# A change to a kernel

A Trainium2 kernel in Tile. Each change is traced through the code before it is run; then its result is given, and at the end why.

## The inputs

From the reference program:

~~~python
D_MODEL = 1024
BATCH = 1
SEQ = 1024
DEPTH = 1
DEC_BATCH = 8
DEC_SEQ = 16
PAST_LEN = 1024
CHUNK = 64
HEAD_DIM = 64
N_HEADS = D_MODEL // HEAD_DIM
N_HEADS_SB = N_HEADS // 2
N_HEADS_CB = N_HEADS - N_HEADS_SB
W_SB = N_HEADS_SB * HEAD_DIM
W_CB = N_HEADS_CB * HEAD_DIM
MIX_WIDTH = W_SB + W_CB
BAND_CHUNKS = 8
BAND = BAND_CHUNKS * CHUNK
REL_MAX = 128
D_FF = -(-8 * D_MODEL // (3 * 256)) * 256
PLE_DIM = 256
QBLOCK = 128
EPS = 1e-6
kernel_name = "hymba_stickbreak_chunkband_stream_step"
_drawn_inputs = setup_inputs
def setup_inputs(seed: int = 0) -> dict:
    key = jax.random.key(seed)
    ks = jax.random.split(key, 24)
    n = jax.random.normal
    f = jnp.float32
    lb = min(BAND, PAST_LEN)
    return {
        "x_prompt": n(ks[0], (BATCH, SEQ, D_MODEL), f),
        "x_sample": n(ks[1], (DEC_BATCH, DEC_SEQ, D_MODEL), f),
        "p_prompt": n(ks[2], (DEPTH, BATCH, SEQ, PLE_DIM), f),
        "p_sample": n(ks[3], (DEPTH, DEC_BATCH, DEC_SEQ, PLE_DIM), f),
        "cache_sb_k": n(ks[4], (DEPTH, DEC_BATCH, PAST_LEN, N_HEADS_SB, HEAD_DIM), f),
        "cache_sb_v": n(ks[5], (DEPTH, DEC_BATCH, PAST_LEN, N_HEADS_SB, HEAD_DIM), f),
        "cache_cb_k": n(ks[6], (DEPTH, DEC_BATCH, lb, N_HEADS_CB, HEAD_DIM), f),
        "cache_cb_v": n(ks[7], (DEPTH, DEC_BATCH, lb, N_HEADS_CB, HEAD_DIM), f),
        "g_mix": 1.0 + 0.05 * n(ks[8], (DEPTH, D_MODEL), f),
        "w_in": n(ks[9], (DEPTH, D_MODEL, 3 * MIX_WIDTH), f) * D_MODEL ** -0.5,
        "rel_table": 0.5 * n(ks[10], (DEPTH, 2 * REL_MAX + 1, N_HEADS_CB), f),
        "g_out_sb": 1.0 + 0.05 * n(ks[11], (DEPTH, W_SB), f),
        "g_out_cb": 1.0 + 0.05 * n(ks[12], (DEPTH, W_CB), f),
        "w_out": n(ks[13], (DEPTH, MIX_WIDTH, D_MODEL), f) * MIX_WIDTH ** -0.5,
        "g_ffn": 1.0 + 0.05 * n(ks[14], (DEPTH, D_MODEL), f),
        "w_gate": n(ks[15], (DEPTH, D_MODEL, D_FF), f) * D_MODEL ** -0.5,
        "w_up": n(ks[16], (DEPTH, D_MODEL, D_FF), f) * D_MODEL ** -0.5,
        "w_down": n(ks[17], (DEPTH, D_FF, D_MODEL), f) * D_FF ** -0.5,
        "g_ple": 1.0 + 0.05 * n(ks[18], (DEPTH, D_MODEL), f),
        "w_ple_gate": n(ks[19], (DEPTH, D_MODEL, D_MODEL), f) * D_MODEL ** -0.5,
        "w_ple_proj": n(ks[20], (DEPTH, PLE_DIM, D_MODEL), f) * PLE_DIM ** -0.5,
        "g_final": 1.0 + 0.05 * n(ks[21], (D_MODEL,), f),
    }
def setup_inputs(seed=0):
    import zlib
    import numpy as np
    out = dict(_drawn_inputs(seed))
    spreads = {}
    factors = {'g_ple': 21.545}
    for name, (base, spread) in spreads.items():
        noise = np.random.default_rng([zlib.crc32(name.encode()), seed]).standard_normal(out[name].shape)
        drawn = base * np.exp(spread * noise) if base else spread * noise
        out[name] = __import__('jax').numpy.asarray(drawn.astype(out[name].dtype))
    for name, factor in factors.items():
        out[name] = (out[name] * factor).astype(out[name].dtype)
    return out
~~~

## The kernel

This version passes the check below.

~~~python
from contextlib import ExitStack
from itertools import zip_longest
import numpy as np
import concourse.bacc as _bacc
import concourse.bass as bass
import concourse.tile as tile
from concourse import mybir
from concourse._compat import with_exitstack
from concourse.bass_utils import run_bass_kernel_spmd as _run
from concourse.masks import make_identity
F32 = mybir.dt.float32
F32R = mybir.dt.float32r
BF16 = mybir.dt.bfloat16
AF = mybir.ActivationFunctionType
ALU = mybir.AluOpType
AX = mybir.AxisListType
PSUM = bass.MemoryType.PSUM
DRAM = bass.MemoryType.DRAM
P = 128
D = 1024
KT = 8
NP = 8
NT = 9
HD = 64
DFF = 2816
EPS = 1e-6
NEG = -1e30
def interleave(main, side, ratio):
    due = 0.0
    for _ in main:
        due += ratio
        while due >= 1.0:
            due -= 1.0
            if next(side, "end") == "end":
                due = float("-inf")
    for _ in side:
        pass
@with_exitstack
def tile_hymba_step(
    ctx: ExitStack,
    tc: tile.TileContext,
    x_prompt: bass.AP,
    x_sample: bass.AP,
    p_prompt: bass.AP,
    p_sample: bass.AP,
    cache_sb_k: bass.AP,
    cache_sb_v: bass.AP,
    cache_cb_k: bass.AP,
    cache_cb_v: bass.AP,
    g_mix: bass.AP,
    w_in: bass.AP,
    rel: bass.AP,
    rel_new: bass.AP,
    g_out_sb: bass.AP,
    g_out_cb: bass.AP,
    w_out: bass.AP,
    g_ffn: bass.AP,
    w_gate: bass.AP,
    w_up: bass.AP,
    w_down: bass.AP,
    g_ple: bass.AP,
    w_ple_gate: bass.AP,
    w_ple_proj: bass.AP,
    g_final: bass.AP,
    consts: bass.AP,
    y_prompt: bass.AP,
    y_sample: bass.AP,
    sb_k_p: bass.AP,
    sb_v_p: bass.AP,
    cb_k_p: bass.AP,
    cb_v_p: bass.AP,
    sb_k_s: bass.AP,
    sb_v_s: bass.AP,
    cb_k_s: bass.AP,
    cb_v_s: bass.AP,
):
    nc = tc.nc
    V, A, G, T = nc.vector, nc.scalar, nc.gpsimd, nc.tensor
    cst = ctx.enter_context(tc.tile_pool(name="cst", bufs=1))
    dram = ctx.enter_context(tc.tile_pool(name="dram", bufs=1, space=DRAM))
    ident = cst.tile([P, P], F32, name="ident")
    make_identity(nc, ident)
    identb = cst.tile([P, P], BF16, name="identb")
    V.tensor_copy(identb, ident)
    maskb = cst.tile([P, P], BF16, name="maskb")
    G.memset(maskb, 0.0)
    G.affine_select(out=maskb, in_=maskb, pattern=[[-1, P]], compare_op=ALU.is_ge, fill=NEG, base=-1,
                    channel_multiplier=1)
    nhalf = cst.tile([P, 16], F32, name="nhalf")
    V.memset(nhalf, -0.5)
    twice = cst.tile([P, HD], F32, name="twice")
    V.tensor_copy(twice[0:HD], ident[0:HD, 0:HD])
    V.tensor_copy(twice[HD:P], ident[HD:P, HD:P])
    g_out = cst.tile([P, KT], F32, name="g_out")
    zero = cst.tile([P, P], F32, name="zero")
    V.memset(zero, 0.0)
    x_tok = [x_prompt[0, t * P : (t + 1) * P, :] for t in range(NP)] + [x_sample.rearrange("b i d -> (b i) d")]
    p_tok = [p_prompt[0, 0, t * P : (t + 1) * P, :] for t in range(NP)] + [
        p_sample[0].rearrange("b i d -> (b i) d")
    ]
    y_tok = [y_prompt[0, t * P : (t + 1) * P, :] for t in range(NP)] + [y_sample.rearrange("b i d -> (b i) d")]
    def mm3(out, ah, al, bh, bl, start, stop):
        T.matmul(out, lhsT=ah, rhs=bh, start=start, stop=False)
        T.matmul(out, lhsT=ah, rhs=bl, start=False, stop=False)
        T.matmul(out, lhsT=al, rhs=bh, start=False, stop=stop)
    def sub(eng, out, a, hi):
        eng.tensor_tensor(out, a, hi.bitcast(F32), op=ALU.subtract)
    def rstd_of(pool, ss, n, scale, tag):
        r = pool.tile([P, n], F32, name="r_" + tag, tag="r_" + tag)
        V.tensor_scalar(r[:, :n], ss, scale, EPS, op0=ALU.mult, op1=ALU.add)
        G.tensor_tensor(r[:, :n], r[:, :n], nhalf[:, :n], op=ALU.pow)
        return r
    def load_row(pool, src, tag):
        t_ = pool.tile([P, D], F32, name="row_" + tag, tag=tag)
        nc.sync.dma_start(t_, src.broadcast_to([P, D]))
        return t_
    class Chunks:
        def __init__(self, pool, pre, width, raws, pairs):
            self.pool, self.pre, self.width, self.raws, self.pairs = pool, pre, width, raws, pairs
        def raw(self, src, k, n):
            r = self.pool.tile([P, self.width], F32, name=self.pre + "raw", tag=self.pre + "raw", bufs=self.raws)
            v = r[:, : k * n].rearrange("p (k n) -> p k n", k=k)
            nc.sync.dma_start(v, src)
            return v
        def pair(self, k, n):
            out = []
            for part in ("hi", "lo"):
                t_ = self.pool.tile([P, self.width], F32R, name=self.pre + part, tag=self.pre + part, bufs=self.pairs)
                out.append(t_[:, : k * n].rearrange("p (k n) -> p k n", k=k))
            return out
        def parts(self, v, k, n, cuts, eng=None):
            h, l = self.pair(k, n)
            s = k // cuts
            for i in range(cuts):
                o = slice(i * s, (i + 1) * s)
                A.copy(h[:, o], v[:, o])
                sub(eng or G, l[:, o], v[:, o], h[:, o])
            return h, l
        def load(self, src, k, n, cuts=2):
            return self.parts(self.raw(src, k, n), k, n, cuts)
    def cols(w, c, n=256):
        return w[:, c * n : (c + 1) * n].rearrange("(k p) c -> p k c", p=P)
    class Transposed:
        def __init__(self):
            self.t = [[[None, None] for g in range(3)] for n in "hl"]
        def add(self, pool, half, name):
            for n in range(2):
                for g in range(3):
                    self.t[n][g][half] = pool.tile([P, KT // 2, 384], F32R, name=f"{name}{'hl'[n]}{g}{half}")
        def rows(self, g, k):
            return [self.t[n][g][k // 4][:, k % 4] for n in range(2)]
        def tok(self, t, k):
            g, o = divmod(t, 3)
            return [v[:, o * P : (o + 1) * P] for v in self.rows(g, k)]
        def dst(self, t, half):
            g, o = divmod(t, 3)
            return [self.t[n][g][half][:, :, o * P : (o + 1) * P] for n in range(2)]
    def transposed(pst, h, hT, t):
        for half in range(2):
            dh, dl = hT.dst(t, half)
            pt = pst.tile([P, 512], F32, name="pt", tag="T")
            for j in range(4):
                c = (half * 4 + j) * P
                T.transpose(pt[:, j * P : (j + 1) * P], h[:, c : c + P], ident)
            pv = pt.rearrange("p (k n) -> p k n", k=4)
            A.copy(dh, pv)
            sub(V, dl, pv, dh)
    def normed(pool, x, g_row, t, bufs=2):
        h = pool.tile([P, D], F32, name="hrow", tag="hrow", bufs=bufs)
        ss = pool.tile([P, 1], F32, name="ss", tag="ss")
        A.activation(h, x, AF.Square, accum_out=ss)
        r = rstd_of(pool, ss, 1, 1.0 / D, "n")
        V.scalar_tensor_tensor(h, x, r[:, 0:1], g_row, op0=ALU.mult, op1=ALU.mult)
        return h
    qkT = [[[dram.tile([4, P, NT * P], F32, name=f"{nm}T{g}{n}") for n in "hl"] for nm in "qk"] for g in range(2)]
    vhl = [dram.tile([2, NT * P, 512], F32, name=f"v{g}") for g in range(2)]
    mixp = [dram.tile([NP * P, P], F32, name=f"mixp{i}") for i in range(8)]
    proj = dram.tile([NT * P, D], F32, name="proj")
    mixs = [dram.tile([8 * P, HD], F32, name=f"mixs{i}") for i in range(2)]
    kv_prompt = {(0, 1): sb_k_p, (0, 2): sb_v_p, (1, 1): cb_k_p, (1, 2): cb_v_p}
    kv_sample = {(0, 1): sb_k_s, (0, 2): sb_v_s, (1, 1): cb_k_s, (1, 2): cb_v_s}
    def qkv_group(grp, ch, hT, stg, pso, pst):
        def parts(n, src, scale=1.0):
            hl = [stg.tile([P, 384], F32R, name=f"st{x}", tag=f"st{x}")[:, :n] for x in "hl"]
            if scale == 1.0:
                A.copy(hl[0], src)
                sub(V, hl[1], src, hl[0])
            else:
                A.activation(hl[0], src, AF.Copy, scale=scale)
                V.scalar_tensor_tensor(hl[1], src, scale, hl[0].bitcast(F32), op0=ALU.mult, op1=ALU.subtract)
            return [x.bitcast(F32) for x in hl]
        def transposed_out(w, c, g, hl):
            for x in range(2):
                nc.sync.dma_start(qkT[grp][w][x][c, :, g * 384 : (g + 1) * 384], hl[x])
        order = [(w, c) for w in (0, 1, 2) for c in range(2)]
        for i, (w, c) in enumerate(order):
                if i == 0:
                    nxt = ch.load(cols(w_in[0], (grp * 3 + w) * 2 + c), KT, 256, 4)
                wh, wl = nxt
                if i + 1 < len(order):
                    w2, c2 = order[i + 1]
                    nxt = ch.load(cols(w_in[0], (grp * 3 + w2) * 2 + c2), KT, 256, 2)
                if w == 0:
                    for pr in range(2):
                        m = slice(pr * P, (pr + 1) * P)
                        for g in range(3):
                            ps = pso.tile([P, 384], F32, name="ps", tag="O")
                            for k in range(KT):
                                mm3(ps, wh[:, k, m], wl[:, k, m], *hT.rows(g, k), k == 0, k == KT - 1)
                            transposed_out(0, c * 2 + pr, g, parts(384, ps, HD**-0.5))
                            yield
                    continue
                for g in range(3):
                    st = stg.tile([P, 3, 256], F32, name="st", tag="st", bufs=2)
                    for o in range(3):
                        ps = pso.tile([P, 256], F32, name="ps", tag="O")
                        for k in range(KT):
                            mm3(ps, *hT.tok(g * 3 + o, k), wh[:, k], wl[:, k], k == 0, k == KT - 1)
                        (V.tensor_copy if o % 2 else A.copy)(st[:, o], ps)
                        if o < 2:
                            yield
                    if w == 1:
                        for pr in range(2):
                            pt = pst.tile([P, 384], F32, name="pt", tag="T")
                            for o in range(3):
                                T.transpose(pt[:, o * P : (o + 1) * P], st[:, o, pr * P : (pr + 1) * P], ident)
                            transposed_out(1, c * 2 + pr, g, parts(384, pt))
                    else:
                        sv = stg.tile([P, 12, 2, HD], F32R, name="sv", tag="sv", bufs=1)
                        flat = st.rearrange("p t (h d) -> p (t h) d", d=HD)
                        A.copy(sv[:, :, 0, :], flat)
                        sub(G, sv[:, :, 1, :], flat, sv[:, :, 0, :])
                        nc.sync.dma_start(
                            vhl[grp][c, g * 384 : (g + 1) * 384, :].rearrange("(t p) n -> p t n", p=P),
                            sv.bitcast(F32).rearrange("p (t h) x d -> p t (h x d)", t=3),
                        )
                    first = 4 if grp else 0
                    ts_ = [t for t in range(g * 3, g * 3 + 3) if first <= t < NP]
                    if ts_:
                        lo, hi = ts_[0], ts_[-1] + 1
                        nc.sync.dma_start(
                            kv_prompt[grp, w][0, 0, (lo - first) * P : (hi - first) * P, c * 4 : c * 4 + 4, :]
                            .rearrange("(t p) h d -> p t (h d)", p=P),
                            st[:, lo - g * 3 : hi - g * 3],
                        )
                    if g == 2:
                        nc.sync.dma_start(
                            kv_sample[grp, w][0, :, :, c * 4 : c * 4 + 4, :].rearrange("b i h d -> (b i) (h d)"),
                            st[:, 2],
                        )
                    yield
    def decode(ch, dk):
        sel = dk.tile([P, 2, P], F32, name="sel")
        nc.sync.dma_start(sel, consts[:, 0:256].rearrange("p (a b) -> p a b", a=2))
        causal = dk.tile([P, 16], F32, name="causal")
        nc.sync.dma_start(causal, consts[:, 256:272])
        bias = dk.tile([P, 528], F32, name="bias")
        nc.sync.dma_start(bias, rel_new)
        new = {}
        def sample(grp, what):
            if what == "v":
                t_ = dk.tile([P, 2, 4, 2, HD], F32R, name="sv")
                nc.sync.dma_start(t_.bitcast(F32).rearrange("p c h x d -> p c (h x d)"),
                                  vhl[grp][:, NP * P :, :].rearrange("c p n -> p c n"))
                new[grp, what] = [t_[:, :, :, x, :] for x in range(2)]
                return
            for x in range(2):
                t_ = dk.tile([P, 4, P], F32R, name=f"s{what}{x}", tag=f"s{what}{x}")
                nc.sync.dma_start(t_.bitcast(F32), qkT[grp]["qk".index(what)][x][:, :, NP * P :].rearrange("c p n -> p c n"))
                new.setdefault((grp, what), []).append(t_)
        for what in "qk":
            sample(0, what)
        qbd = []
        for i in range(2):
            pair = [dk.tile([P, 4, P], F32R, name=f"qbd{i}{j}") for j in range(2)]
            for t_ in pair:
                G.tensor_copy(t_, zero.unsqueeze(1).broadcast_to([P, 4, P]))
            qbd.append(pair)
        yield
        nkc = [4, 2]
        batch = [{"grp": grp, "b": b} for grp in range(2) for b in range(8)]
        seq = []
        for n in range(17):
            ks = [("k", n, c) for c in range(nkc[batch[n]["grp"]])] if n < 16 else []
            vs = [("v", n - 1, c) for c in range(nkc[batch[n - 1]["grp"]])] if n else []
            for pieces in zip_longest(ks, vs):
                seq += [x for x in pieces if x]
        raws, split = {}, {}
        def fetch(i):
            kind, n, c = seq[i]
            grp, b = batch[n]["grp"], batch[n]["b"]
            src = ((cache_sb_k, cache_cb_k) if kind == "k" else (cache_sb_v, cache_cb_v))[grp]
            src = src[0, b, c * 256 : (c + 1) * 256]
            raws[i] = ch.raw(src.rearrange("(n p) h d -> p n (h d)", p=P), 2, 512)
        def prepare(i):
            kind, n, c = seq[i]
            st, raw = batch[n], raws.pop(i)
            grp, b = st["grp"], st["b"]
            last = c == nkc[grp] - 1
            if kind == "v":
                h, l = ch.parts(raw, 2, 512, 1)
                own = [st["wn"]] if last else []
                split[i] = h, l, flip([st["w"][:, n * P : (n + 1) * P] for n in (2 * c, 2 * c + 1)] + own)
                return
            if c == 0:
                qT = new[grp, "q"]
                q = st["q"] = qbd[n % 2]
                for part in range(2):
                    for half in range(2):
                        s = slice(half * 64, half * 64 + 64)
                        flat = q[part].rearrange("p a b -> p (a b)")[s]
                        dst = bass.AP(
                            tensor=flat.tensor,
                            offset=flat[:, half * 16 : half * 16 + 1].offset,
                            ap=[flat.ap[0], [160, 4], [1, 16]],
                        )
                        G.tensor_copy(dst, qT[part][s, :, b * 16 : b * 16 + 16].bitcast(F32))
                st["w"] = dk.tile([P, nkc[grp] * 256 + 16], F32, name="wdec", tag="w", bufs=2)
                st["mx"] = None
            nk = 272 if last else 256
            kh, kl = ch.pair(4, nk)
            for m in range(2):
                pt = ps["d"].tile([P, 512], F32, name="pt", tag="T")
                for pr in range(4):
                    T.transpose(pt[:, pr * P : (pr + 1) * P], raw[:, m, pr * P : (pr + 1) * P], ident)
                pv = pt.rearrange("p (k n) -> p k n", k=4)
                A.copy(kh[:, :, m * P : (m + 1) * P], pv)
                sub(V, kl[:, :, m * P : (m + 1) * P], pv, kh[:, :, m * P : (m + 1) * P])
            if last:
                kT = new[grp, "k"]
                G.tensor_copy(kh[:, :, 256:272], kT[0][:, :, b * 16 : b * 16 + 16].bitcast(F32))
                G.tensor_copy(kl[:, :, 256:272], kT[1][:, :, b * 16 : b * 16 + 16].bitcast(F32))
                if n == 7:
                    sample(1, "q")
                    sample(1, "k")
            split[i] = kh, kl, None
        def flip(srcs):
            pt = ps["d"].tile([P, 512], F32, name="pt", tag="T")
            for i, src in enumerate(srcs):
                T.transpose(pt[:, i * P : (i + 1) * P], src, ident)
            wt = dk.tile([P, 3, 2, P], F32R, name="wt", tag="wt", bufs=2)[:, : len(srcs)]
            wv = wt.rearrange("p n q (h x i) -> p (n q h) x i", h=4, x=2)
            pv = pt[:, : len(srcs) * P].rearrange("p (m i) -> p m i", i=16)
            A.copy(wv[:, :, 0, :], pv)
            sub(V, wv[:, :, 1, :], pv, wv[:, :, 0, :])
            return wt
        def scores(st, c, kh, kl):
            grp = st["grp"]
            nk = 272 if c == nkc[grp] - 1 else 256
            q, w = st["q"], st["w"][:, c * 256 : c * 256 + nk]
            sc = ps["s"].tile([P, 512], F32, name="sdec", tag="S")[:, :nk]
            for pr in range(4):
                mm3(sc, q[0][:, pr], q[1][:, pr], kh[:, pr], kl[:, pr], pr == 0, pr == 3)
            if grp == 0:
                A.activation(w, sc, AF.Sigmoid)
            else:
                mx = dk.tile([P, 1], F32, name="mx", tag="mx", bufs=4)
                V.tensor_tensor_reduce(w, sc, bias[:, c * 256 : c * 256 + nk], 1.0,
                                       -3e38 if st["mx"] is None else st["mx"], ALU.add, ALU.max, accum_out=mx)
                st["mx"] = mx
        def weights(st):
            n_old = nkc[st["grp"]] * 256
            n_all = n_old + 16
            if st["grp"] == 0:
                w = st["w"]
                G.tensor_tensor(w[:, n_old:], w[:, n_old:], causal, op=ALU.mult)
                keep = dk.tile([P, n_all], F32, name="keep", tag="keep", bufs=1)
                G.tensor_scalar(keep, w, -1.0, 1.0, op0=ALU.mult, op1=ALU.add)
                rev = keep[:, ::-1]
                V.tensor_tensor_scan(rev, rev, zero[:, 0:1].to_broadcast([P, n_all]), 1.0, op0=ALU.mult, op1=ALU.add)
                V.tensor_tensor(w[:, : n_all - 1], w[:, : n_all - 1], keep[:, 1:], op=ALU.mult)
                st["rs"] = None
            else:
                w, mx = st["w"], st["mx"]
                sm = dk.tile([P, 1], F32, name="sm", tag="sm", bufs=2)
                rs = dk.tile([P, 1], F32, name="rs", tag="rs", bufs=2)
                V.tensor_scalar(mx, mx, -1.0, None, op0=ALU.mult)
                A.activation(w, w, AF.Exp, bias=mx, accum_out=sm)
                V.reciprocal(rs, sm)
                st["rs"] = rs
            wn = dk.tile([P, P], F32, name="wn", tag="wn", bufs=2)
            G.tensor_copy(wn, zero[:, :P])
            b = st["b"]
            G.tensor_copy(wn[:, b * 16 : b * 16 + 16], st["w"][:, n_old:])
            st["wn"] = wn
        def outputs(st, c, vh, vl, wt):
            if c == 0:
                st["acc"] = ps["a"].tile([P, 2, 256], F32, name="acc", tag="A")
            acc, last = st["acc"], nkc[st["grp"]] - 1
            def add(wt_, vh_, vl_, first, last):
                for q in range(2):
                    s = wt_[:, q]
                    T.matmul(acc[:, q], lhsT=s, rhs=vh_[:, q], start=(first and q == 0), stop=False)
                    T.matmul(acc[:, q], lhsT=s, rhs=vl_[:, q], start=False, stop=(last and q == 1))
            for n in range(2):
                add(wt[:, n], *[v[:, n].rearrange("p (q c) -> p q c", q=2) for v in (vh, vl)], c == 0 and n == 0, False)
            if c == last:
                if st["b"] == 0:
                    sample(st["grp"], "v")
                add(wt[:, 2], *new[st["grp"], "v"], False, True)
        def finish(st):
            b, acc = st["b"], st["acc"]
            own = dk.tile([P, 2, 64], F32, name="own", tag="own", bufs=2)
            av = acc.rearrange("p q (h d) -> p q h d", h=4)
            for h in range(4):
                s = slice(h * 32, h * 32 + 32)
                (V.tensor_copy if h % 2 else A.copy)(own[s], av[s, :, h, :])
            po = ps["d"].tile([P, 64], F32, name="po", tag="T")
            for q in range(2):
                T.matmul(po, lhsT=sel[:, q], rhs=own[:, q], start=(q == 0), stop=(q == 1))
            ss = dk.tile([P, 1], F32, name="ssd", tag="ssd", bufs=2)
            on = dk.tile([P, 64], F32, name="on", tag="on", bufs=2)
            ow = dk.tile([P, 64], F32, name="ow", tag="ow", bufs=2)
            if st["rs"] is not None:
                V.tensor_scalar(on, po, st["rs"], None, op0=ALU.mult)
            else:
                V.tensor_copy(on, po)
            A.activation(ow, on, AF.Square, accum_out=ss)
            r = rstd_of(dk, ss, 1, 1.0 / HD, "d")
            V.tensor_scalar(ow, on, r[:, 0:1], None, op0=ALU.mult)
            nc.sync.dma_start(mixs[st["grp"]][b * P : (b + 1) * P, :], ow)
        fetch(0)
        fetch(1)
        prepare(0)
        for i, (kind, n, c) in enumerate(seq):
            if i + 2 < len(seq):
                fetch(i + 2)
            late = i + 1 < len(seq) and seq[i + 1][2] == 0 and kind == "k"
            if i + 1 < len(seq) and not late:
                prepare(i + 1)
            h, l, wt = split.pop(i)
            if kind == "k":
                scores(batch[n], c, h, l)
                if c == nkc[batch[n]["grp"]] - 1:
                    weights(batch[n])
            else:
                outputs(batch[n], c, h, l, wt)
                if c == nkc[batch[n]["grp"]] - 1:
                    finish(batch[n])
            if late:
                prepare(i + 1)
            yield
    def attention(ap_, ps, lag):
        def prepare(p8):
            grp, pr = divmod(p8, 4)
            st = {"pr": pr, "grp": grp}
            if grp:
                st["rs"] = ap_.tile([P, NP, 2], F32, name="rsum", tag="rsum", bufs=2)
            return st
        def head(st, hh):
            grp, pr = st["grp"], st["pr"]
            hs = slice(hh * 64, hh * 64 + 64)
            (qh, ql), (kh, kl) = [[qkT[grp][w][x][pr] for x in range(2)] for w in range(2)]
            hd = {}
            for nm, parts in (("qq", (ql, qh) if hh else (qh, ql)), ("kkh", (kh, kh))):
                t_ = ap_.tile([P, D], F32R, name=nm, tag=nm, bufs=2)
                for i in range(2):
                    nc.sync.dma_start(t_[i * 64 : i * 64 + 64].bitcast(F32), parts[i][hs, :D])
                hd[nm] = t_
            if hh == 0:
                st["kl"] = ap_.tile([P, D], F32R, name="kl", tag="kl", bufs=2)
                nc.sync.dma_start(st["kl"].bitcast(F32), kl[:, :D])
            hd["kl"], hd["qh"] = st["kl"][hs], hd["qq"][hs]
            vv = ap_.tile([P, NP, 2, HD], F32R, name="vv", tag="vv", bufs=2)
            hc = ((pr % 2) * 2 + hh) * P
            nc.sync.dma_start(
                vv.bitcast(F32).rearrange("p t x d -> p t (x d)"),
                vhl[grp][pr // 2, : NP * P, hc : hc + P].rearrange("(t p) n -> p t n", p=P),
            )
            hd["v"] = vv
            if st["grp"]:
                toep = ap_.tile([P, D], F32, name="toep", tag="keepa", bufs=3)[:, :640]
                nc.sync.dma_start(toep, rel[st["pr"] * 2 + hh])
                G.memset(toep[0:64, 576:640], NEG)
                G.memset(toep[64:128, 0:64], NEG)
                hd["toep"] = toep
            st[hh] = hd
        def scores(st, hh, t):
            grp, hd = st["grp"], st[hh]
            kb0 = max(0, t - 4) if grp else 0
            n = (t + 1 - kb0) * P
            w = ap_.tile([P, D], F32, name="w", tag="wa", bufs=lag + 1)[:, :n]
            cut = {5: 384, 6: 512, 7: 512, 8: 512}.get(n // P, n)
            qs = slice(t * P, (t + 1) * P)
            mx = None
            for lo, hi in ((0, cut), (cut, n)):
                if lo == hi:
                    break
                sc = ps["s"].tile([P, 512], F32, name="S", tag="S")[:, : hi - lo]
                kc = slice(kb0 * P + lo, kb0 * P + hi)
                diag = not grp and hi == n
                T.matmul(sc, lhsT=hd["qq"][:, qs], rhs=hd["kkh"][:, kc], start=True, stop=False)
                T.matmul(sc, lhsT=hd["qh"][:, qs], rhs=hd["kl"][:, kc], start=False, stop=not diag)
                if diag:
                    T.matmul(sc[:, hi - lo - P :], lhsT=identb, rhs=maskb, start=False, stop=True)
                if not grp:
                    A.activation(w[:, lo:hi], sc, AF.Sigmoid)
                else:
                    m = ap_.tile([P, 1], F32, name="mxp", tag="mxp", bufs=6)
                    V.tensor_tensor_reduce(w[:, lo:hi], sc, hd["toep"][:, 640 - n + lo : 640 - n + hi], 1.0,
                                           -3e38 if mx is None else mx, ALU.add, ALU.max, accum_out=m)
                    mx = m
            if not grp:
                keep = ap_.tile([P, D], F32, name="keep", tag="keepa", bufs=3)[:, :n]
                V.tensor_scalar(keep, w, -1.0, 1.0, op0=ALU.mult, op1=ALU.add)
                rev = keep[:, ::-1]
                V.tensor_tensor_scan(rev, rev, zero[:, 0:1].to_broadcast([P, n]), 1.0, op0=ALU.mult, op1=ALU.add)
                G.tensor_tensor(w[:, : n - 1], w[:, : n - 1], keep[:, 1:], op=ALU.mult)
            else:
                V.tensor_scalar(mx, mx, -1.0, None, op0=ALU.mult)
                A.activation(w, w, AF.Exp, bias=mx, accum_out=st["rs"][:, t, hh : hh + 1])
            return w
        def flip(st, hh, t, w):
            grp = st["grp"]
            g = t // 2
            kb0 = max(0, t - 4) if grp else 0
            base = max(0, 2 * g - 4) if grp else 0
            if t % 2 == 0:
                st["wt"] = [ap_.tile([P, 8, 256], F32R, name=f"wt{n}", tag=f"wta{n}", bufs=2) for n in "hl"]
            wth, wtl = st["wt"]
            nb = t + 1 - kb0
            for c0 in range(0, nb, 4):
                c1 = min(c0 + 4, nb)
                pt = ps["t"].tile([P, 512], F32, name="pt", tag="T")
                for c in range(c0, c1):
                    T.transpose(pt[:, (c - c0) * P : (c - c0 + 1) * P], w[:, c * P : (c + 1) * P], ident)
                pv = pt[:, : (c1 - c0) * P].rearrange("p (k n) -> p k n", n=P)
                ks = slice(kb0 + c0 - base, kb0 + c1 - base)
                qs = slice((t % 2) * P, (t % 2) * P + P)
                A.copy(wth[:, ks, qs], pv)
                sub(V, wtl[:, ks, qs], pv, wth[:, ks, qs])
            return st["wt"]
        def outputs(st, hh, g, wt):
            wth, wtl = wt
            grp = st["grp"]
            og, gq = divmod(g, 2)
            base = max(0, 2 * g - 4) if grp else 0
            nkb = 2 * g + 2 - base
            if gq == 0:
                st["po"] = ps["o"].tile([P, 512], F32, name="po", tag="O")
            po = st["po"]
            order = [2 * g] + [kb for kb in range(base, 2 * g + 2) if kb != 2 * g]
            for i, kb in enumerate(order):
                c0, c1 = 0, 256
                if kb == 2 * g + 1:
                    c0 = P
                if grp and kb == 2 * g - 4:
                    c1 = P
                vs = st[hh]["v"][:, kb].rearrange("p a d -> p (a d)")
                dst = po[:, gq * 256 + c0 : gq * 256 + c1]
                T.matmul(dst, lhsT=vs, rhs=wth[:, kb - base, c0:c1], start=(i == 0), stop=False)
                T.matmul(dst, lhsT=vs, rhs=wtl[:, kb - base, c0:c1], start=False, stop=(i == nkb - 1))
            if gq == 1:
                ob = ap_.tile([P, 512], F32, name="ob", tag="ob", bufs=3)
                A.copy(ob, po)
                st.setdefault(("ob", hh), []).append(ob)
        def finish(st, hh):
            pr, grp = st["pr"], st["grp"]
            pt = ps["t"].tile([P, 512], F32, name="pt", tag="T")
            for og, ob in enumerate(st.pop(("ob", hh))):
                for j in range(4):
                    o = (og * 4 + j) * HD
                    T.matmul(pt[:, o : o + HD], lhsT=ob[:, j * P : (j + 1) * P], rhs=twice, start=True, stop=True)
            osb = ap_.tile([P, NP, HD], F32, name="osb", tag="osb", bufs=1)
            A.copy(osb.rearrange("p t d -> p (t d)"), pt)
            sq = ap_.tile([P, NP, HD], F32, name="sq", tag="sq", bufs=1)
            A.activation(sq, osb, AF.Square)
            ss = ap_.tile([P, NP], F32, name="sso", tag="sso", bufs=2)
            V.tensor_reduce(ss, sq, axis=AX.X, op=ALU.add)
            if grp:
                rs = st["rs"][:, :, hh]
                V.reciprocal(rs, rs)
                V.tensor_tensor(ss, ss, rs, op=ALU.mult)
                V.tensor_tensor(ss, ss, rs, op=ALU.mult)
                r = rstd_of(ap_, ss, NP, 1.0 / HD, "o")
                G.tensor_tensor(r, r, rs, op=ALU.mult)
            else:
                r = rstd_of(ap_, ss, NP, 1.0 / HD, "o")
            if hh == 0:
                st["on"] = ap_.tile([P, NP, P], F32, name="on", tag="on", bufs=1)
            on = st["on"]
            G.tensor_tensor(on[:, :, hh * HD : hh * HD + HD], osb, r.unsqueeze(2).broadcast_to([P, NP, HD]), op=ALU.mult)
            if hh == 1:
                nc.sync.dma_start(mixp[grp * 4 + pr][:, :].rearrange("(t p) c -> p t c", p=P), on)
        def run(p8s):
            units = [(pr, hh, t) for pr in p8s for hh in range(2) for t in range(NP)]
            ws, wts = {}, {}
            for i in range(len(units) + lag + 2 + 2):
                if i < len(units):
                    pr, hh, t = units[i]
                    if t == 3:
                        if hh == 0:
                            head(st[pr], 1)
                        elif pr < 7:
                            st[pr + 1] = prepare(pr + 1)
                            head(st[pr + 1], 0)
                    ws[i] = scores(st[pr], hh, t)
                j = i - lag
                if 0 <= j < len(units):
                    pr, hh, t = units[j]
                    wts[j] = flip(st[pr], hh, t, ws.pop(j))
                k = j - 1
                if 0 <= k < len(units):
                    pr, hh, t = units[k]
                    wt = wts.pop(k)
                    if t % 2:
                        outputs(st[pr], hh, t // 2, wt)
                m = k - 2
                if 0 <= m < len(units) and units[m][2] == NP - 1:
                    finish(st[units[m][0]], units[m][1])
                yield
        st = {0: prepare(0)}
        head(st[0], 0)
        return run
    left, right = ExitStack(), ExitStack()
    ps = {}
    def pool(stack, name, side, bufs=1):
        return stack.enter_context(tc.tile_pool(name=name, bufs=bufs, side=side, reuse_waits="tile"))
    def banks(stack, side, **n):
        for k, m in n.items():
            ps[k] = stack.enter_context(
                tc.tile_pool(name=f"ps_{k}_{len(pool_names)}", bufs=m, space=PSUM, side=side, reuse_waits="tile")
            )
            pool_names.append(k)
    pool_names = []
    def advance(main, side, ratio, steps=None):
        due, n = 0.0, 0
        while steps is None or n < steps:
            if next(main, "end") == "end":
                break
            n += 1
            due += ratio
            while due >= 1.0:
                due -= 1.0
                next(side, None)
        return n
    banks(right, "right", d=2, a=1)
    banks(left, "left", t=2, o=2, s=1)
    ch = Chunks(pool(left, "w1", "left"), "w", 2048, 1, 2)
    hp = pool(left, "h1", "left")
    stg = pool(left, "stg", "left", 2)
    hT = Transposed()
    hT.add(hp, 0, "hT")
    hT.add(hp, 1, "hT")
    with tc.tile_pool(name="x1", bufs=2, side="right") as xp:
        for t in range(NT):
            x = xp.tile([P, D], F32, name="x", tag="x", bufs=4)
            nc.sync.dma_start(x, x_tok[t])
            if t == 0:
                g_row = load_row(xp, g_mix[0:1, :], "grow")
            transposed(ps["t"], normed(xp, x, g_row, t, 3), hT, t)
    for i, g in enumerate((g_out_sb, g_out_cb)):
        nc.sync.dma_start(g_out[:, i * 4 : i * 4 + 4], g.rearrange("o (k p) -> p (o k)", p=P))
    first = qkv_group(0, ch, hT, stg, ps["o"], ps["t"])
    for _ in range(32):
        next(first)
    dstack = ExitStack()
    dp = pool(dstack, "dA", "right")
    dec = decode(Chunks(dp, "d", 1088, 2, 2), dp)
    advance(first, dec, 0.6)
    advance(qkv_group(1, ch, hT, stg, ps["o"], ps["t"]), dec, 0.9)
    left.close()
    banks(left, "left", s=2, t=2, o=1)
    at = pool(left, "at", "left")
    att = attention(at, ps, 3)(range(8))
    pstack = ExitStack()
    pp = pool(pstack, "pp", "left", 2)
    def embed():
        wc = Chunks(pp, "p", 1024, 1, 2)
        wj = [wc.load(w_ple_proj[0][:, c * 512 : c * 512 + 512].rearrange("(k p) c -> p k c", p=P), 2, 512)
              for c in range(2)]
        for t in range(NT):
            pn = pp.tile([P, 256], F32, name="pn", tag="pn")
            nc.sync.dma_start(pn, p_tok[t])
            pt = ps["t"].tile([P, 512], F32, name="pt", tag="T")
            for j in range(2):
                T.transpose(pt[:, j * P : (j + 1) * P], pn[:, j * P : (j + 1) * P], ident)
            pT = [pp.tile([P, 2, P], F32R, name=f"pT{n}", tag=f"pT{n}") for n in "hl"]
            pv = pt[:, :256].rearrange("p (k n) -> p k n", k=2)
            A.copy(pT[0], pv)
            sub(V, pT[1], pv, pT[0])
            for c in range(2):
                ps_ = ps["s"].tile([P, 512], F32, name="pj", tag="S")
                for k in range(2):
                    mm3(ps_, pT[0][:, k], pT[1][:, k], wj[c][0][:, k], wj[c][1][:, k], k == 0, k == 1)
                o = pp.tile([P, 512], F32, name="pjo", tag="pjo", bufs=1)
                A.copy(o, ps_)
                nc.sync.dma_start(proj[t * P : (t + 1) * P, c * 512 : c * 512 + 512], o)
                yield
    def both(a, b, start, ratio):
        due = 0.0
        for n, _ in enumerate(a):
            yield
            if n < start:
                continue
            due += ratio
            while due >= 1.0:
                due -= 1.0
                next(b, None)
    pj = embed()
    advance(both(att, pj, 4, 0.5), dec, 0.4, 4 * 2 * NP)
    for _ in pj:
        pass
    pstack.close()
    advance(att, dec, 0.7, 48)
    for _ in dec:
        pass
    dstack.close()
    right.close()
    hT = Transposed()
    hT.add(pool(ctx, "h3", "right"), 0, "hU")
    xr = pool(ctx, "xr", "right")
    x1 = [xr.tile([P, D], F32, name=f"x1_{t}") for t in range(NT)]
    mp = pool(dstack, "mp", "right", 2)
    wp = Chunks(pool(dstack, "wA", "right"), "w", 1024, 1, 2)
    banks(dstack, "right", m=2)
    ms = [None]
    def mix(k):
        if k % 4 == 0:
            ms[0] = mp.tile([P, 512], F32, name="ms", tag="ms", bufs=1)
            for b in range(8):
                nc.sync.dma_start(ms[0][b * 16 : b * 16 + 16, :].rearrange("p (h d) -> p h d", h=8),
                                  mixs[k // 4][b * P : (b + 1) * P, :].rearrange("(h i) d -> i h d", h=8))
        for g in range(3):
            n = min(3, NP - g * 3)
            m = mp.tile([P, 3, P], F32, name="mixn", tag="mixn", bufs=3)
            nc.sync.dma_start(m[:, :n], mixp[k][g * 384 : g * 384 + n * P, :].rearrange("(t p) c -> p t c", p=P))
            pt = ps["m"].tile([P, 384], F32, name="pt", tag="M")
            for o in range(3):
                t = g * 3 + o
                src = m[:, o] if t < NP else ms[0][:, (k % 4) * P : (k % 4 + 1) * P]
                T.transpose(pt[:, o * P : (o + 1) * P], src, ident)
            h, l = hT.rows(g, k)
            gk = g_out[:, k : k + 1]
            A.activation(h, pt, AF.Copy, scale=gk)
            V.scalar_tensor_tensor(l, pt, gk, h.bitcast(F32), op0=ALU.mult, op1=ALU.subtract)
            yield
    def half_out():
        for k in range(4):
            yield from mix(k)
        for c in range(4):
            wh, wl = wp.load(w_out[0, :512, c * 256 : (c + 1) * 256].rearrange("(k p) c -> p k c", p=P), 4, 256)
            for t in range(NT):
                if c == 0:
                    nc.sync.dma_start(x1[t], x_tok[t])
                acc = ps["m"].tile([P, 256], F32, name="acc", tag="M")
                for k in range(4):
                    mm3(acc, *hT.tok(t, k), wh[:, k], wl[:, k], k == 0, k == 3)
                xs = x1[t][:, c * 256 : (c + 1) * 256]
                V.tensor_tensor(xs, xs, acc, op=ALU.add)
                yield
    side = half_out()
    advance(att, side, 1.5)
    left.close()
    hT.add(pool(ctx, "h3b", "left"), 1, "hU")
    gr = pool(ctx, "gr", "left")
    lstack = ExitStack()
    p3 = pool(lstack, "ph3", "left", 2)
    wo = Chunks(p3, "o", 1024, 1, 4)
    w_b = [
        wo.parts(wo.raw(w_out[0, 512:, c * 256 : c * 256 + 256].rearrange("(k p) c -> p k c", p=P), 4, 256), 4, 256, 1, V)
        for c in range(4)
    ]
    for k in range(4, 8):
        for _ in mix(k):
            next(side, None)
    for _ in side:
        pass
    dstack.close()
    ch = Chunks(pool(ctx, "w3", "right"), "w", 2048, 2, 2)
    ps_o = ctx.enter_context(tc.tile_pool(name="p3o", bufs=4, space=PSUM, reuse_waits="tile"))
    ps_t = ctx.enter_context(tc.tile_pool(name="p3t", bufs=2, space=PSUM, reuse_waits="tile"))
    g_row = load_row(gr, g_ffn[0:1, :], "grow")
    nxt = ch.load(cols(w_gate[0], 0), KT, 256)
    for t in range(NT):
        for half in range(2):
            acc = ps_o.tile([P, 512], F32, name="acc", tag="O")
            for c in range(2):
                wh, wl = w_b[half * 2 + c]
                for k in range(4):
                    mm3(acc[:, c * 256 : c * 256 + 256], *hT.tok(t, 4 + k), wh[:, k], wl[:, k], k == 0, k == 3)
            xs = x1[t][:, half * 512 : half * 512 + 512]
            V.tensor_tensor(xs, xs, acc, op=ALU.add)
        transposed(ps_t, normed(p3, x1[t], g_row, t), hT, t)
    lstack.close()
    with tc.tile_pool(name="ph4", bufs=2) as p4:
        def gated(cf, w, sg, ready=None):
            wh, wl = ready or ch.load(cols((w_gate, w_up)[w][0], cf), KT, 256)
            if w == 0:
                out = (p4.tile([P, 2, NT * P], F32, name="sg", tag="sg", bufs=1),)
            else:
                out = tuple(p4.tile([P, 2, NT * P], F32R, name=f"act{n}", tag=f"act{n}", bufs=1) for n in "hl")
            for f, g in ((0, 0), (0, 1), (1, 0), (1, 1), (0, 2), (1, 2)):
                    ps = ps_o.tile([P, 384], F32, name="ps", tag="O")
                    for k in range(KT):
                        mm3(ps, wh[:, k, f * P : (f + 1) * P], wl[:, k, f * P : (f + 1) * P], *hT.rows(g, k),
                            k == 0, k == KT - 1)
                    s = slice(g * 384, (g + 1) * 384)
                    t_ = p4.tile([P, 384], F32, name="tmp", tag="tmp")
                    if w == 0:
                        A.activation(t_, ps, AF.Sigmoid)
                        V.tensor_tensor(out[0][:, f, s], t_, ps, op=ALU.mult)
                    else:
                        V.tensor_tensor(t_, sg[:, f, s], ps, op=ALU.mult)
                        A.copy(out[0][:, f, s], t_)
                        sub(G, out[1][:, f, s], t_, out[0][:, f, s])
            return out
        def down(cf, act, last=None):
            wh, wl = ch.load(w_down[0, cf * 256 : (cf + 1) * 256, :].rearrange("(f p) c -> p f c", p=P), 2, D)
            for t in range(NT):
                s = slice(t * P, (t + 1) * P)
                for half in range(2):
                    o = slice(half * 512, half * 512 + 512)
                    ps = ps_o.tile([P, 512], F32, name="ps", tag="O")
                    for f in range(2):
                        mm3(ps, act[0][:, f, s], act[1][:, f, s], wh[:, f, o], wl[:, f, o], f == 0, f == 1)
                    V.tensor_tensor(x1[t][:, o], x1[t][:, o], ps, op=ALU.add)
                if last:
                    last(t)
        ncf = DFF // 256
        act = None
        for cf in range(ncf + 1):
            sg = gated(cf, 0, None, nxt if cf == 0 else None)[0] if cf < ncf else None
            if act is not None:
                if cf == ncf:
                    g_row = load_row(gr, g_ple[0:1, :], "grow")
                    down(cf - 1, act, lambda t: transposed(ps_t, normed(p4, x1[t], g_row, t), hT, t))
                else:
                    down(cf - 1, act)
            if cf < ncf:
                act = gated(cf, 1, sg)
    with tc.tile_pool(name="ph5", bufs=2) as p5:
        gf_row = load_row(gr, g_final[0:1, :], "grow")
        for c in range(4):
            wh, wl = ch.load(cols(w_ple_gate[0], c), KT, 256, 2)
            o = slice(c * 256, (c + 1) * 256)
            for t in range(NT):
                pj = p5.tile([P, 256], F32, name="pj", tag="pj", bufs=4)
                nc.sync.dma_start(pj, proj[t * P : (t + 1) * P, o])
                ps = ps_o.tile([P, 256], F32, name="ps", tag="O")
                for k in range(KT):
                    mm3(ps, *hT.tok(t, k), wh[:, k], wl[:, k], k == 0, k == KT - 1)
                sg = p5.tile([P, 256], F32, name="sgp", tag="sgp")
                A.activation(sg, ps, AF.Sigmoid)
                V.tensor_tensor(sg, sg, pj, op=ALU.mult)
                G.tensor_tensor(x1[t][:, o], x1[t][:, o], sg, op=ALU.add)
                if c == 3:
                    nc.sync.dma_start(y_tok[t], normed(p5, x1[t], gf_row, t))
INPUTS = (
    "x_prompt", "x_sample", "p_prompt", "p_sample", "cache_sb_k", "cache_sb_v", "cache_cb_k", "cache_cb_v",
    "g_mix", "w_in", "rel_table", "g_out_sb", "g_out_cb", "w_out", "g_ffn", "w_gate", "w_up", "w_down",
    "g_ple", "w_ple_gate", "w_ple_proj", "g_final",
)
OUT_SHAPES = (
    (1, 1024, 1024), (8, 16, 1024),
    (1, 1, 1024, 8, 64), (1, 1, 1024, 8, 64), (1, 1, 512, 8, 64), (1, 1, 512, 8, 64),
    (1, 8, 16, 8, 64), (1, 8, 16, 8, 64), (1, 8, 16, 8, 64), (1, 8, 16, 8, 64),
)
def _consts():
    c = np.zeros((P, 272), np.float32)
    for h in range(4):
        for x in range(2):
            for i in range(16):
                for q in range(2):
                    c[h * 32 + x * 16 + i, q * P + (q * 4 + h) * 16 + i] = 1.0
    for h in range(8):
        for i in range(16):
            c[h * 16 + i, 256 : 256 + i] = 1.0
    return c
def kernel(**inputs):
    arrays = {}
    for n in INPUTS:
        a = np.ascontiguousarray(np.asarray(inputs[n]))
        if n == "rel_table":
            a = np.pad(a[0, ::-1, :].T, ((0, 0), (639 - 128, 0)), mode="edge")
            a = np.ascontiguousarray(np.lib.stride_tricks.sliding_window_view(a, 640, axis=1)[:, 127::-1])
        elif n == "g_final":
            a = a.reshape(1, D)
        arrays[n] = a
        if n == "rel_table":
            arrays["rel_new"] = np.ascontiguousarray(a[:, :16, :528].reshape(P, 528))
    arrays["consts"] = _consts()
    nc = _bacc.Bacc("TRN2", target_bir_lowering=False, num_devices=1)
    aps = {
        n: nc.dram_tensor(f"in_{n}", a.shape, mybir.dt.from_np(a.dtype), kind="ExternalInput").ap()
        for n, a in arrays.items()
    }
    outs = [
        nc.dram_tensor(f"out_{i}", s, F32, kind="ExternalOutput").ap() for i, s in enumerate(OUT_SHAPES)
    ]
    with tile.TileContext(nc, schedule_with_timeline_sim=True) as tc:
        tile_hymba_step(tc, *aps.values(), *outs)
    r = _run(nc, [{f"in_{n}": a for n, a in arrays.items()}], core_ids=[0])
    return tuple(r.results[0][f"out_{i}"] for i in range(len(OUT_SHAPES)))
~~~

## The check

Each version is built for the chip and then run in the instruction-level simulator with its race detector on. The run must end, and the outputs must be finite and agree with the reference within bounds. A version can fail by a data race, a semaphore race, a deadlock, NaN or inf, wrong values, a read of memory that it has not written, or a refusal by the build. The simulator fills memory that was never written with NaN and refuses most reads of bytes that still belong to an earlier tile. Tile gives a tile its slot at its first write; tiles of one tag take their slots in the order in which the code first writes them, while other ready work may be reordered; a deadlock over slots is found when the kernel is built.

## Change 1, to the kernel above

~~~diff
--- before.py
+++ after.py
@@ -25,6 +25,7 @@
 DFF = 2816
 EPS = 1e-6
 NEG = -1e30
+N0, R0, R1, R2, R3 = 32, 1.5, 2.0, 0.4, 0.7
 def interleave(main, side, ratio):
     due = 0.0
     for _ in main:
@@ -192,7 +193,7 @@
         def transposed_out(w, c, g, hl):
             for x in range(2):
                 nc.sync.dma_start(qkT[grp][w][x][c, :, g * 384 : (g + 1) * 384], hl[x])
-        order = [(w, c) for w in (0, 1, 2) for c in range(2)]
+        order = [(w, c) for w in (1, 0, 2) for c in range(2)]
         for i, (w, c) in enumerate(order):
                 if i == 0:
                     nxt = ch.load(cols(w_in[0], (grp * 3 + w) * 2 + c), KT, 256, 4)
@@ -649,16 +650,16 @@
             if t == 0:
                 g_row = load_row(xp, g_mix[0:1, :], "grow")
             transposed(ps["t"], normed(xp, x, g_row, t, 3), hT, t)
-    for i, g in enumerate((g_out_sb, g_out_cb)):
-        nc.sync.dma_start(g_out[:, i * 4 : i * 4 + 4], g.rearrange("o (k p) -> p (o k)", p=P))
     first = qkv_group(0, ch, hT, stg, ps["o"], ps["t"])
-    for _ in range(32):
+    for _ in range(N0):
         next(first)
     dstack = ExitStack()
     dp = pool(dstack, "dA", "right")
     dec = decode(Chunks(dp, "d", 1088, 2, 2), dp)
-    advance(first, dec, 0.6)
-    advance(qkv_group(1, ch, hT, stg, ps["o"], ps["t"]), dec, 0.9)
+    advance(first, dec, R0)
+    for i, g in enumerate((g_out_sb, g_out_cb)):
+        nc.sync.dma_start(g_out[:, i * 4 : i * 4 + 4], g.rearrange("o (k p) -> p (o k)", p=P))
+    advance(qkv_group(1, ch, hT, stg, ps["o"], ps["t"]), dec, R1)
     left.close()
     banks(left, "left", s=2, t=2, o=1)
     at = pool(left, "at", "left")
@@ -698,11 +699,11 @@
                 due -= 1.0
                 next(b, None)
     pj = embed()
-    advance(both(att, pj, 4, 0.5), dec, 0.4, 4 * 2 * NP)
+    advance(both(att, pj, 4, 0.5), dec, R2, 4 * 2 * NP)
     for _ in pj:
         pass
     pstack.close()
-    advance(att, dec, 0.7, 48)
+    advance(att, dec, R3, 48)
     for _ in dec:
         pass
     dstack.close()
~~~

### Trace

1. The diff, hunk by hunk.
   - Constants: `N0, R0, R1, R2, R3 = 32, 1.5, 2.0, 0.4, 0.7` are new Python numbers and touch no memory.
   - `order` in `qkv_group` becomes w in (1, 0, 2). This moves the trace order of weight chunks through tags `wraw`, `whi`, `wlo`, and of the writes to `qkT`.
   - The `g_out` DMAs move from before `qkv_group(0)` to between the two groups. They write `g_out` [128, 8] in SBUF.
   - `range(N0)` is the same count as before, 32.
   - `advance(first, dec, ...)` goes from 0.6 to 1.5, and the group 1 call from 0.9 to 2.0. This changes where decode code is traced relative to the projections. The DRAM tiles `qkT[...]` and `vhl[...]` lie between the two.
   - R2 = 0.4 and R3 = 0.7 equal the old literals.

2. Yields of `qkv_group`. For w == 0 there are 2 × 3 = 6 yields per c, so 12. For w == 1 each g gives two yields at `if o < 2` and one at its end, so 9 per c and 18 in all. w == 2 likewise gives 18. The total is 48 under either order. After 32 yields, the old order has done q (12), k (18) and two yields of v. The new order has done k (18), q (12) and two of v. Both w = 0 and w = 1 of group 0 are therefore fully traced before `decode` is created, and `sample(0, "q")` and `sample(0, "k")` have writers. That part closes.

3. Does the reordered weight stream index correctly? With i = 0 it loads `(grp * 3 + 1) * 2 + 0`, then each i + 1 takes `w2, c2` from the same list. The column index follows w, so weights and destination agree: at i = 2, w = 0 takes column chunk `(grp*3+0)*2+0`. `nxt` is two pairs deep with `pairs` = 2, as before: one pair in use and one being prepared. The first write of the third pair comes after the last read of the first in trace order. No slot cycle follows.

4. `g_out` is first read in `mix`, at `gk = g_out[:, k : k + 1]`, called from `half_out` and the later k loop. Both lie well after the moved DMAs. The write precedes every read in the trace; closed.

5. Decode steps as numbers. The first `next(dec)` ends at the `yield` after the `qbd` fill. Step 2 runs `fetch(0)`, `fetch(1)`, `prepare(0)` and the body for i = 0. Step s thus runs i = s − 2. The list `seq` for group 0 (`nkc` = 4) is: n = 0 gives k at i = 0..3. n = 1 gives k1c0, v0c0, k1c1, v0c1, k1c2, v0c2, k1c3, v0c3 at i = 4..11. So `("v", 0, 3)` is i = 11, step 13.

6. What does step 13 read? `outputs` has `if c == last:` then `if st["b"] == 0: sample(st["grp"], "v")`. That emits the DMA from `vhl[grp][:, NP * P :, :].rearrange("c p n -> p c n")`: rows 1024..1151 of both c = 0 and c = 1. Who writes them? Only the w == 2 branch does: `vhl[grp][c, g * 384 : (g + 1) * 384, :]`, where g = 2 covers rows 768..1151. For c = 0, g = 2 this is traced just before yield 39. For c = 1, g = 2 it is traced just before yield 48.

7. Where does step 13 fall now? `advance` takes main step m (yield 32 + m), then adds the ratio.
   - m = 1: due 1.5, one dec step.
   - m = 2: 3 dec steps in all.
   - m = 8: 12 dec steps.
   - m = 9: floor(13.5) = 13, so dec step 13 is traced here, at yield 41.
   - m = 16: 24 dec steps, yield 48, then `first` ends.

   At yield 41 the group is inside w = 2, c = 1, g = 0. Rows 1024..1151 of `vhl[0][0]` have a writer (yield 39, m = 7). Rows 1024..1151 of `vhl[0][1]` have none until m = 16.

8. Can the dependency tracker reorder this into correctness? Dependencies come from accesses in trace order. The later `vhl` write at m = 16 becomes a write after a read and is held behind the `sample` DMA. The read has no earlier writer for that half, so it takes whatever the DRAM tile held before, which is never-written memory. The scheduler cannot let the write go first. With the old ratio, floor(0.6 × 16) = 9 dec steps fell inside `first`, so step 13 came in group 1 with both halves written. That confirms the count against the passing version.

9. Is that memory perhaps unused? `t_` is [P, 2, 4, 2, HD] and `new[0, "v"]` goes to `add(wt[:, 2], *new[...], False, True)`, with q = 0 and q = 1 both matmul operands. The c = 1 half is multiplied for every batch of group 0. Zero weights in `wn` do not hide it, since zero times NaN is NaN. The unwritten bytes go into `acc`, then `own` and `mixs[0]`.

10. The other ratio. During group 1, dec steps are 24 + 2m. `prepare` for `("k", 7, 3)`, i = 58, runs in the body of i = 57, step 59, and calls `sample(1, "q")` and `sample(1, "k")`. 24 + 2m reaches 59 at m = 18. By yield 18 of group 1 only w = 1 is done, so `qkT[1][0]` has no sample columns yet: they are traced at yields 19..30. This is another read of unwritten DRAM. `("v", 8, 1)` is i = 69, step 71, reached at m = 24; group 1 has by then traced no v at all, so `sample(1, "v")` has no writer either.

11. Engines and space. No operand, dtype, tile size or pool changes, so no engine rule is touched. The right side still holds `dA` over the same span. PSUM pools `d`, `a`, `t`, `o`, `s` are unchanged, and `banks` is called at the same places. Semaphores remain the builder's own.

12. Weighing. The certain fault on every schedule is the read by `sample(0, "v")` of `vhl[0][1]` rows 1024..1151 ahead of their only writer, followed by the group 1 q and v reads. A race is unlikely, because the late write is ordered behind the read. The likely report is a read of never-written memory. NaN downstream in the sample outputs is the same fault seen later and is the nearest alternative.

Verdict before the run: it reads memory that it has not written, or goes out of bounds (chance of passing: 2 in 100).

### Result

The version produced NaN or inf.

~~~text
NonfiniteError: v0_88 has 65536 nan elements, 50%
~~~

## Trying a fix

Steps 6 to 9 found it: `v0_88` is `vhl[0]`, and `sample(0, "v")` reads 2 × 128 × 512 = 131072 elements, of which the unwritten c = 1 half is 65536, the 50%. Step 10's group 1 reads are the same slip. `R0` and `R1` must let writers finish first.

~~~diff
--- before.py
+++ after.py
@@ -26,5 +26,5 @@
 EPS = 1e-6
 NEG = -1e30
-N0, R0, R1, R2, R3 = 32, 1.5, 2.0, 0.4, 0.7
+N0, R0, R1, R2, R3 = 32, 0.8, 1.2, 0.4, 0.7
 def interleave(main, side, ratio):
     due = 0.0
~~~

At most 12 decode steps are traced in group 0, so step 13 follows its last `vhl[0]` write. In group 1, step 59 falls near yield 40, past the q writes at 30. Step 71 stays outside, since 12 + 57 = 69 steps are traced by yield 48. Pools and the new order remain; both ratios still exceed the old 0.6 and 0.9. A slot cycle from the denser decode trace is the remaining, small risk. Chance of passing: 92 in 100.

The patched version passed the check.

The run confirms that `R0` = 0.8 and `R1` = 1.2 cure the reads of unwritten DRAM; the patched version was not run on a chip. No order is added beyond moving decode steps later in the trace. Given up is part of the denser interleaving: 69 decode steps are traced in the two groups, against all 97 with the ratios of change 1 and 52 before it. The two ratios were not tested apart, and the lines themselves still hold no guard against a larger ratio.

## Why change 1 failed

A tile dependency follows trace order, so a DRAM read traced before its writer gets no wait on it. Before the change the literals 0.6 and 0.9 gave 9 decode steps in group 0, short of step 13, and 9 + 43 = 52 in the two groups, short of steps 59 and 71. A chip would be harmed (not run): it would load whatever those DRAM bytes held.

The trace in hindsight. The cause was reached and the unwritten read was right, but the check reports it as NaN, which the trace ranked second. Steps 6 and 7 decided it. The words that missed are in step 12: "The likely report is a read of never-written memory"; the report is of nan elements. The second faults of step 10, the group 1 q and v reads, are absent in the patched version: step 59 comes at main step 40, after the 30 yields of k and q, and step 71 after the 69 steps of the two groups. The failing run stopped before showing them.

To carry over. When a change alters how many consumer steps are traced per producer step, compute for each cross-generator DRAM read the producer yield at which it is traced, and compare it with the yield that traces the last write it needs.
